# A change to a kernel

A Trainium2 kernel in raw Bass. Each change is traced through the code before it is run; then its result is given, and at the end why.

## The inputs

From the reference program:

~~~python
D_MODEL = 1024
BATCH = 1
SEQ = 512
DEPTH = 1
DEC_BATCH = 8
DEC_SEQ = 8
PAST_LEN = 1024
PAGE_SIZE = 128
SSM_WIDTH = D_MODEL // 2
SSM_GROUP = 16
SSM_GROUPS = SSM_WIDTH // SSM_GROUP
SSM_STATE = 64
N_HEADS = 8
N_KV_HEADS = 2
Q_PER_KV = N_HEADS // N_KV_HEADS
HEAD_DIM = 64
ATTN_WIDTH = N_HEADS * HEAD_DIM
KV_WIDTH = N_KV_HEADS * HEAD_DIM
WINDOW = 128
ROPE_DIM = HEAD_DIM // 4
ROPE_THETA = 500000.0
SPLITS = [SSM_WIDTH, SSM_WIDTH + ATTN_WIDTH, SSM_WIDTH + ATTN_WIDTH + KV_WIDTH,
          SSM_WIDTH + ATTN_WIDTH + 2 * KV_WIDTH, SSM_WIDTH + ATTN_WIDTH + 2 * KV_WIDTH + D_MODEL]
IN_WIDTH = SSM_WIDTH + ATTN_WIDTH + 2 * KV_WIDTH + 2 * D_MODEL
PEER_HEADS = 8
PEER_KEYS = 128
PEER_EXPERTS = PEER_KEYS * PEER_KEYS
PEER_KEY_DIM = 128
PEER_HALF = PEER_KEY_DIM // 2
PEER_TOPK = 16
PEER_BLOCK = 128
ALPHA = (2.0 * DEPTH) ** 0.25
BETA = (8.0 * DEPTH) ** -0.25
LN_EPS = 1e-5
NEG_INF = -1e30
kernel_name = "hybrid_s5_swa_peer_deepnorm_step"
~~~

The reference program's inputs, by name, type and shape:

~~~text
x_prompt: float32 [1, 512, 1024]
x_sample: float32 [8, 8, 1024]
cache_k_win: float32 [1, 8, 128, 2, 64]
cache_v_win: float32 [1, 8, 128, 2, 64]
state_ssm_re: float32 [1, 8, 32, 64]
state_ssm_im: float32 [1, 8, 32, 64]
w_in: float32 [1, 1024, 3328]
b_in: float32 [1, 3328]
ssm_a_re: float32 [1, 32, 64]
ssm_a_im: float32 [1, 32, 64]
ssm_log_dt: float32 [1, 32]
ssm_b_re: float32 [1, 32, 64, 16]
ssm_b_im: float32 [1, 32, 64, 16]
ssm_c_re: float32 [1, 32, 16, 64]
ssm_c_im: float32 [1, 32, 16, 64]
ssm_d: float32 [1, 512]
w_glu: float32 [1, 512, 2048]
b_glu: float32 [1, 2048]
attn_sinks: float32 [1, 8]
w_attn_up: float32 [1, 512, 1024]
w_out: float32 [1, 1024, 1024]
ln1_g: float32 [1, 1024]
ln1_b: float32 [1, 1024]
peer_wq: float32 [1, 1024, 1024]
peer_k1: float32 [1, 8, 128, 64]
peer_k2: float32 [1, 8, 128, 64]
peer_u: float32 [1, 16384, 1024]
peer_v: float32 [1, 16384, 1024]
ln2_g: float32 [1, 1024]
ln2_b: float32 [1, 1024]
~~~

## The kernel

This version passes the check below. Parts that the changes do not touch are left out, as marked.

~~~python
import math
from contextlib import ExitStack
import numpy as np
import concourse.bass as bass
from concourse import mybir
F32, U32 = mybir.dt.float32, mybir.dt.uint32
ALU, ACT = mybir.AluOpType, mybir.ActivationFunctionType
AX = mybir.AxisListType.X
DM, SEQ, NSEQ, STEP, PAST = 1024, 512, 8, 8, 1024
SSM, G, GC, NS = 512, 32, 16, 64
NH, NKV, HD, WIN, ROPE = 8, 2, 64, 128, 16
HP = NH // NKV
NE, KEYS, TOPK, HALF = 16384, 128, 16, 64
# ... lines 14 to 18 left out
TILES = [(0, 64)] + [(64 + 128 * j, 128) for j in range(4)]
# ... lines 20 to 23 left out
ORDER = [1, 0, 2, 3, 4]
PIECES = 8
LATER_PIECES = 6
EARLY = 72
U_PLACES = ([0, 1, 2, 3, 4, 5, 10], [0, 1, 2, 3, 10, 11], [0, 1, 2, 3] + list(range(6, 12)))
V_PLACES = ([0, 1, 2, 3, 4, 5, 6, 7, 8], [0, 1, 2, 3, 4, 5], [0, 1, 2, 3, 4, 5] + list(range(9, 15)))
V_LAG = {1: 4, 0: 4, 2: 4, 3: 4, 4: 8}
LAST_BY_VECTOR = 8
SPREAD = 184
CHOSEN_FROM, CHOSEN_TO = 50, 112
COST = {"top": (5.0, 0), "choose": (4.6, 0), "index": (5.0, 0), "sc": (0, 2.5), "s": (4.1, 1.0), "p": (2.8, 0), "pt": (0, 1.4),
        "pv": (0.4, 1.6), "qkv": (2.4, 10.3), "turn": (0, 1.2), "gs": (0, 5.5), "ga": (0, 5.5), "merge": (2.2, 8.2), "wo": (0, 3.5), "wo_last": (0, 7.0), "drain_wo": (0.7, 0),
        "ln": (6.2, 0), "xt": (0, 1.3), "wq": (0.3, 5.5), "fold": (0, 0), "wait": (4.0, 0), "final": (7.0, 0)}
DOT, V_BY_VECTOR, V_BY_TENSOR = 1.31, 1.29, 1.95
SLOT, LANDING, IN_FLIGHT = 2.6, 4.0, 4
VECTOR_BEHIND = {"qkv": 2, "s": 1, "p": 1, "pv": 1, "merge": 2, "drain_wo": 1, "ln": 1}
# ... lines 40 to 46 stand in the diff
          ("cc", 2 * GP * GC), ("k12", NH * KEYS), ("maskp", 2 * WIN),
          ("h0", 2 * GP * NSEQ), ("dskip", G * GC), ("masks", 2 * (WIN + 64)), ("rope", 5 * ROPE), ("bgs", 8), ("bga", 8), ("bglu", 16),
          ("sinkp", NH), ("sinks", NKV), ("iota", TOPK), ("bqkv", 768)]
SM, _c = {}, 0
for _n, _w in _SMALL:
    SM[_n] = (_c, _c + _w)
    _c += _w
SMC = _c
def n_slots(t):
    return 64 if t == 0 else 128
def choices(t):
    return CHOICES.get(t, [(0, 4), (4, 8)])
def part_of(t, h):
    return next(p for p, (h0, h1) in enumerate(choices(t)) if h0 <= h < h1)
def chosen(t, p):
    return sum(len(choices(o)) for o in ORDER[:ORDER.index(t)]) + p + 1
def schedule():
    gates = lambda m: [("gs", 0, m), ("ga", 0, m)]
    s = [("tables",), ("u",), ("ut",), ("uc",), ("qkv", 0), ("ca", 0), ("qkv", 1), ("ca", 1), ("wt",),
         ("turn", 0), ("turn", 1), ("ws",), ("rec",), ("k", 0), ("k", 1),
         ("ss",)] + gates(0) + gates(1) + gates(2) + gates(3)
    s += [("pvs",), ("s", 0, 0), ("p", 0, 0)] + gates(4) + gates(5) + [("pt", 0, 0), ("pv", 0, 0), ("s", 0, 1), ("p", 0, 1)] + gates(6) + gates(7)
# ... lines 69 to 78 stand in the diff
    for n in range(1, len(parts)):
# ... lines 80 to 87 stand in the diff
            mix.append(first[n])
    for m in range(8):
        mix += [[("gs", 1, m)], [("ga", 1, m)], [("merge", 1, m)]]
    mix += [[("wo", k)] for k in range(8)]
    mix += [[("drain_wo", 2, 0), ("drain_wo", 2, 1), ("wo_last", 4, 0)], [("ln", 2)], [("wo_last", 4, 1)]]
    mix += [[("drain_wo", 3, 0), ("drain_wo", 3, 1)], [("ln", 3)], [("drain_wo", 4, 0), ("drain_wo", 4, 1), ("xt", 2)], [("ln", 4)], [("xt", 3)]]
    mix += [[("wait",)], [("xt", 4)], [("wait",)]] + [[("wq", 1, h)] for h in range(8)]
    mix += [[("sc", 2, 0), ("sc", 2, 1)], [("wait",)]] + [[("top", 2, h)] for h in range(2)] + [[("choose", 2, 0)], [("index", 2, 0)]]
    tops = [[("top", 0, h)] for h in range(4)] + [[("choose", 0, 0), ("sc", 0, 1)], [("index", 0, 0)]]
    tops += [[("top", 0, h)] for h in range(4, 8)] + [[("choose", 0, 1)], [("index", 0, 1), ("fold",)]]
    cost = lambda entry: sum(sum(COST[i[0]]) for i in entry)
    rate = sum(cost(e) for e in mix + tops) / SPREAD
    slots, placed = 0, 0.0
    for t in ORDER[:2]:
        for c in range(n_slots(t) // HALF_STEP):
            s.append(("peer", t, c))
            if c == 1 and t != ORDER[0]:
                s.append(("final", ORDER[0]))
            for k in range(HALF_STEP):
# ... lines 107 to 110 left out
                while mix and placed + sum(map(cost, entries)) + cost(mix[0]) / 2 <= rate * slots:
                    entries.append(mix.pop(0))
# ... lines 113 to 116 left out
    assert not mix and not tops
    late = [[("top", 2, 2)], [("top", 2, 3), ("sc", 2, 2)], [("choose", 2, 1)], [("index", 2, 1)]]
    late += [[("top", 2, h)] for h in range(4, 8)] + [[("choose", 2, 2)], [("index", 2, 2)]]
    for t in ORDER[2:]:
        s.append(("banks", t))
        nxt = [("sc", t + 1, 0), ("sc", t + 1, 1)] + [("top", t + 1, h) for h in range(4)] + [("choose", t + 1, 0), ("index", t + 1, 0)]
        nxt += [("top", t + 1, h) for h in range(4, 8)] + [("choose", t + 1, 1), ("index", t + 1, 1)]
        for c in range(n_slots(t) // HALF_STEP):
            s.append(("peer", t, c))
            if c == 1:
                s.append(("final", ORDER[ORDER.index(t) - 1]))
# ... lines 128 to 133 left out
    s.append(("final", ORDER[-1]))
    return s
def mixer_first(items):
    out, held = [], None
    for item in items:
# ... lines 139 to 146 left out
def half_steps_behind(items, lag):
    out, held, begun, between = [], [], False, False
    for item in items:
# ... lines 150 to 169 left out
def rows_on_vector(items):
    steps = [(t, c) for t in ORDER[:2] for c in range(n_slots(t) // HALF_STEP)]
    load = []
    for engine, order in enumerate((half_steps_behind(items, VECTOR_BEHIND), mixer_first(items))):
        sums, n = [0.0] * (len(steps) + 1), -1 + engine
        for item in order:
            if item[0] == "peer" and item[1] not in ORDER[:2]:
# ... lines 177 to 197 left out
    ns = n_slots(ORDER[-1])
    return out | {(ORDER[-1], k) for k in range(ns - LAST_BY_VECTOR + 1, ns, 2)}
def item_jobs(item):
# ... lines 201 to 236 left out
    if k == "wo":
        return [(("wo", t, hf), "D", [(1, "wo", i) for i in range(8)]) for t in (2, 3) for hf in range(2)] if a[0] == 0 else []
    if k == "wo_last":
        return [(("wo", *a), "D", [(a[0] > 1, "wo", i) for i in range(8)])]
    if k == "xt":
        return [(("xt", a[0], hf), "A", []) for hf in range(2)]
    if k == "wq":
        return [(("wq", *a), "A", [(a[0], "wq", a[1])])]
    if k in ("wqf", "wql"):
        return [((k, *a), "A", [(0, "wq", a[0])])]
    if k == "sc":
        return [(("sc", a[0], side, a[1]), "S", []) for side in range(2)]
    if k == "last":
        return [(("po", a[0], hf), "P", []) for hf in range(2)]
    return []
class Plan:
    def __init__(self):
        self.items = schedule()
# ... lines 255 to 261 stand in the diff
            kinds[item[0]] = kinds.get(item[0], 0) + 1
            self.index[item] = kinds[item[0]]
            for key, who, pieces in item_jobs(item):
                if key[0] == "po":
                    bank = 6 + key[2]
                elif key[0] == "sc":
                    bank = key[2] + (4 if key[3] == 0 or key[1] < 2 else 2)
                elif at < scores:
                    bank, turn = turn % 8, turn + 1
                else:
                    bank, turn = turn % 4, turn + 1
# ... lines 273 to 282 left out
            if item[0] == "top" and item[2] + 1 == choices(item[1])[part_of(*item[1:])][1]:
                scores_read += 2
            self.passed[item] = (n, counts["D"], counts["A"], scores_read)
def hybrid_step(nc, io):
    plan = Plan()
    pieces = plan.pieces
    slot_of, nth_of, before_in_slot, holds = {}, {}, {}, {}
    ahead, late = [(0, "wq", h) for h in range(AHEAD)], [(1, "wo", i) for i in (6, 7)]
    for i, p in enumerate(pieces):
        slot = PIECES + ahead.index(p) if p in ahead else PIECES + AHEAD + late.index(p) if p in late else \
# ... lines 293 to 297 left out
    with ctx:
        def sb(name, shape, dt=F32):
            return ctx.enter_context(nc.sbuf_tensor(name, shape, dt))
        def sem(name):
            return ctx.enter_context(nc.semaphore(name))
# ... lines 303 to 306 left out
        R = sb("region", [128, 31944])
# ... lines 308 to 310 left out
        stat = sb("stat", [128, 80])
# ... lines 312 to 322 left out
        def view(at, *dims):
            v = R[:, at:at + math.prod(dims)]
            if len(dims) == 2:
                v = v.rearrange("p (a b) -> p a b", a=dims[0])
            if len(dims) == 3:
                v = v.rearrange("p (a b c) -> p a b c", a=dims[0], b=dims[1])
            if len(dims) == 4:
                v = v.rearrange("p (a b c d) -> p a b c d", a=dims[0], b=dims[1], c=dims[2])
            return v
# ... lines 332 to 352 left out
        def P_of(j, kv):
            return Pg[(2 if kv else 1) if j else 0]
        PTg = [view(3328, 2, 4, 128), view(28800, 2, 4, 128)]
        kc, vc = view(23296, NSEQ, WIN), view(23296 + 1024, NSEQ, WIN)
        sg = view(11008, 2, 8, 192)
        gateg = [view(2304, 2, 1, 192), view(23936, 2, 3, 384)]
        partg = [view(2688, 2, 192), view(30848, 2, 384)]
        mTg = [view(23296, KT, 192), view(27776, KT, 384)]
        q2P0, q2B = view(23296, NH, WIN), view(23936, NH, 384)
        def q2T(t, h):
            if t > 1:
                return q2B[:, h, rel(t):rel(t) + TILES[t][1]]
            if t == 1 and h < AHEAD:
                return view(2304 + 128 * h, 128)
            if t == 1 and h > 4:
                return view(25472 + 128 * (h - 5), 128)
            return q2P0[:, h, :] if t else hgT[:, h // 2, 64 * (h % 2):64 * (h % 2) + 64]
        ln1, ln2 = view(11008, 2, DM), view(18176, 2, DM)
        x1 = [view(a, DM) for a in (0, 1024, 15104, 16128, 17152)]
        early_rows = [view(15104 + 1024 * i, DM) for i in range(5)]
        ring_u = [view(5888 + 1024 * i, DM) for i in range(4)] + early_rows[0:2] + [wring[:, i, :] for i in (0, 1, 2, 3, 6, 7)]
        ring_v = [view(a, DM) for a in (9984, 20224, 21248, 22272)] + [disc[:, 0:DM], small[:, SM["h0"][0]:SM["h0"][0] + DM]] + \
                 early_rows[2:5] + [wring[:, 4 + i, :] for i in range(2)] + [view(27008 + 1024 * i, DM) for i in range(4)]
        late_place = [view(23936 + 1024 * i, 1024) for i in range(2)]
        def weights(p):
            return wring[:, slot_of[p], :] if slot_of[p] < PIECES else late_place[slot_of[p] - PIECES - AHEAD] if p[0] else \
                ring_v[AHEAD_PLACES + slot_of[p] - PIECES]
        diag = small[:, SM["bb"][0]:SM["cc"][1]].rearrange("p (a b) -> p a b", a=DIAGS)
        cand = view(13056, TOPK, TOPK)
        eq = view(13056, NH * TOPK // 2, TOPK)
        acc = view(14080, DM)
        scr = view(2048, 256)
        v16, i16f = view(2304, 2, NH, TOPK), view(2560, 2, NH, TOPK)
        top = view(2816, NH, TOPK)
        posf, ef = view(2944, 2, NH * TOPK), view(3200, 2, NH * TOPK)
        gts, gtf = view(3456, 2, 128), view(3712, 64)
        hdot, hact, aact = view(3776, 2, 128), view(4032, 2, 128), view(4288, 2, 128)
        i16 = view(4544, 2, NH, TOPK).bitcast(U32)
        pos = view(4800, NH, TOPK).bitcast(U32)
        pos2 = view(4928, 2, NH * TOPK).bitcast(U32)
        idx, idxf = view(5184, 2, 128).bitcast(U32), view(5440, 64).bitcast(U32)
# ... lines 394 to 396 left out
        filled = sem("bank_filled")
        drained = {"D": sem("bank_drained_by_vector"), "A": sem("bank_drained_by_scalar"), "S": sem("scores_read_by_vector"),
                   "P": sem("row_sums_read_by_vector")}
        w_here = [sem(f"weights_in_slot{i}") for i in range(PIECES + AHEAD + 2)]
        small_in, xT_in, caches_in, x_in, ln_in = (sem(n) for n in ("small_in", "xT_in", "caches_in", "x_in", "ln_in"))
        tables_in = sem("ssm_parameters_in")
        xT2_in, x2_in, ln2_in = sem("xT2_in"), sem("x2_in"), sem("ln2_in")
        vstep, astep, pstep = sem("vector_step"), sem("scalar_step"), sem("gpsimd_step")
        tables_ready = sem("ssm_tables_ready")
        toep_zero = sem("toeplitz_zeroed")
        kernel_ready = sem("impulse_response_ready")
        toep_in = sem("toeplitz_placed")
        states_ready, later_states = sem("chunk_states_ready"), sem("later_chunk_states_ready")
        roped = sem("rotary_done")
        scored = sem("scores_masked")
        expd_s = sem("exponentials_ready")
        inverse_s = sem("inverse_sums_ready")
        probs = sem("probabilities_ready")
        sig = sem("gates_ready")
        merged = sem("merged_part_ready")
        var_s, std_s = sem("variance_ready"), sem("deviation_ready")
# ... lines 418 to 424 stand in the diff
        dots, v_used, v_used_d = sem("u_dot_done"), sem("v_rows_used"), sem("v_rows_used_by_vector")
        act_s, a_s, diag_s = sem("gelu_ready"), sem("activation_ready"), sem("diagonal_ready")
        y_s, y_out = sem("y_tile_ready"), sem("y_stored")
        kv_out, ssm_out, win_out = sem("kv_stored"), sem("ssm_stored"), sem("cached_window_stored")
        block = ctx.enter_context(nc.Block())
        def wait_item(eng, item):
            f, d, a, sc = plan.passed[item]
            eng.wait_ge(filled, f)
            eng.wait_ge(drained["D"], d)
            eng.wait_ge(drained["A"], a)
            if sc:
                eng.wait_ge(drained["S"], sc)
# ... lines 437 to 441 left out
        for t in ORDER:
# ... lines 443 to 447 left out
        class Ring:
            def __init__(self, places):
                self.place, self.nth, self.before, holds = [], [], [], {}
                for q in range(len(on_dve)):
                    part, first = (0, 0) if q < EARLY else (1, EARLY) if q < slot_base[2] else (2, slot_base[2])
                    p = places[part][(q - first) % len(places[part])]
# ... lines 454 to 461 left out
        def _(sp):
            xv = io["xT"].rearrange("(k p) n -> p k n", p=128)
            sp.dma_start(xT[:, :, 0:192], xv[:, :, 0:192]).then_inc(xT_in, 16)
            for i, p in enumerate(pieces):
# ... lines 466 to 473 left out
                if p == (1, "gs", 5):
                    wait_item(sp, ("sc", 0, 1))
# ... lines 476 to 479 left out
                    for t in GROUPS[1]:
                        t0, tn = TILES[t]
                        sp.dma_start(x1[t][0:tn, :], io["x"][t0:t0 + tn, :]).then_inc(x2_in, 16)
# ... lines 483 to 486 left out
        def _(pool):
# ... lines 488 to 517 left out
            nc.gpsimd.tensor_tensor(st1, H[:, :, :, 0:NSEQ], a8[:, 0].unsqueeze(3).broadcast_to([128, 2, GP, NSEQ]), ALU.mult).then_inc(pstep, 1)
            nc.gpsimd.tensor_tensor(st2, H[:, 1::-1, :, 0:NSEQ], a8[:, 1].unsqueeze(3).broadcast_to([128, 2, GP, NSEQ]),
# ... lines 520 to 526 left out
            for t in GROUPS[0]:
                t0, tn = TILES[t]
                pool.dma_start(x1[t][0:tn, :], io["x"][t0:t0 + tn, :]).then_inc(x_in, 16)
            wait_item(pool, ("merge", 0, 7))
            pool.dma_start(ln1, io["lnp"].rearrange("p (a b) -> p a b", a=4)[:, 0:2, :]).then_inc(ln_in, 16)
            wait_item(pool, ("ht",))
            def place(q):
                t = next(t for t in ORDER[::-1] if slot_base[t] <= q)
                return t, q - slot_base[t], idxf if t == 0 else idx[:, ORDER.index(t) % 2, :]
            def u_row(q):
# ... lines 537 to 541 left out
                for p, (h0, h1) in enumerate(choices(t)):
                    if t and k == TOPK * h0:
                        pool.wait_ge(idx_s, chosen(t, p))
# ... lines 545 to 552 left out
            def v_row(q):
# ... lines 554 to 556 left out
                elif v_at.place[q] in range(AHEAD_PLACES, AHEAD_PLACES + AHEAD):
                    pool.wait_ge(filled, plan.filled[("wql", AHEAD - 1)])
                pool.indirect_dma_start(ring_v[v_at.place[q]], None, io["pv"],
                                        bass.IndirectOffsetOnAxis(ind[:, k:k + 1], 0)).then_inc(g_v[v_at.place[q]], 16)
            for t in ORDER:
                first, end = slot_base[t], slot_base[t] + n_slots(t)
                for q in range(first, end):
                    u_row(q)
                    if q - V_LAG[t] >= first:
# ... lines 566 to 569 left out
        def _(pe):
# ... lines 571 to 763 left out
            def do_wo(k):
                if k == 0:
                    after(("up", 1, 7))
                w = arrived(1, "wo", k)
                for t in (2, 3):
                    for hf in range(2):
                        b = enter(("wo", t, hf)) if k == 0 else bank[plan.bank[("wo", t, hf)]]
                        last = mm(b[:, :], mTg[1][:, k, rel(t):rel(t) + 128], w[:, 512 * hf:512 * hf + 512], start=k == 0, stop=k == KT - 1)
                        if k == KT - 1:
                            last.then_inc(filled, 1)
            def do_wo_last(t, hf):
                g, tn = group(t), TILES[t][1]
                after(("up" if g else "gl", g, 7))
                b = enter(("wo", t, hf))
                for k in range(KT):
                    w = arrived(g, "wo", k)
                    last = mm(b[0:tn, :], mTg[g][:, k, rel(t):rel(t) + tn], w[:, 512 * hf:512 * hf + 512], start=k == 0, stop=k == KT - 1)
# ... lines 781 to 788 stand in the diff
                        last = tr(b[:, 128 * i:128 * i + tn], x1[t][0:tn, 128 * k:128 * k + 128], ident[0:tn, 0:tn])
                    last.then_inc(filled, 1)
            def do_wq(g, h):
                c0, cn = COLS[g]
                after(("xt", GROUPS[g][-1], 1))
                b = enter(("wq", g, h))
                w = arrived(g, "wq", h).rearrange("p (k n) -> p k n", k=8)
                for k in range(KT):
                    last = mm(b[:, 0:cn], w[:, k, :], xT[:, k, c0:c0 + cn], start=k == 0, stop=k == KT - 1)
                last.then_inc(filled, 1)
            def do_wqf(h):
                after(("xt", 1, 1))
                b = enter(("wqf", h))
                w = arrived(0, "wq", h).rearrange("p (k n) -> p k n", k=8)
                for k in range(KT):
                    last = mm(b[:, 0:128], w[:, k, :], xT[:, k, 64:192], start=k == 0, stop=k == KT - 1)
                last.then_inc(filled, 1)
            def do_wql(h):
                after(("xt", 0, 1))
                b = enter(("wql", h))
                w = arrived(0, "wq", h).rearrange("p (k n) -> p k n", k=8)
                for k in range(KT):
                    last = mm(b[:, 0:64], w[:, k, :], xT[:, k, 0:64], start=k == 0, stop=k == KT - 1)
                last.then_inc(filled, 1)
# ... lines 813 to 819 stand in the diff
                    rows = slice(64 * side, 64 * side + 64)
                    b = enter(("sc", t, side, i))
                    for h in range(h0, h1):
                        last = mm(b[0:tn, 128 * (h - h0):128 * (h - h0) + 128], q2T(t, h)[rows], k12[rows, h, :],
                                  start=True, stop=True)
                    last.then_inc(filled, 1)
            def weigh(t, slots):
                tn, ns, base = TILES[t][1], n_slots(t), slot_base[t]
                for k in slots:
                    q = base + k
# ... lines 830 to 850 left out
            here = {"u": do_u, "ut": do_ut, "uc": do_uc, "wt": do_wt, "k": do_k, "ws": do_ws, "y": do_y, "ht": do_ht, "qkv": do_qkv,
                    "turn": do_turn, "ss": do_ss, "pvs": do_pvs, "s": do_s, "pt": do_pt, "pv": do_pv, "gs": do_gs, "ga": do_ga, "ups": do_ups, "merge": do_merge,
                    "wo": do_wo, "wo_last": do_wo_last, "xt": do_xt, "wq": do_wq, "wqf": do_wqf, "wql": do_wql, "sc": do_sc, "peer": do_peer, "last": do_last}
            for item in mixer_first(plan.items):
# ... lines 855 to 857 left out
        def _(dve):
            V = nc.vector
            steps = [0]
            def step(ins):
                steps[0] += 1
                ins.then_inc(vstep, 1)
                dve.wait_ge(vstep, steps[0])
# ... lines 865 to 871 left out
            def cmul(out, x, y, t1, t2):
                n = x.shape[2]
                step(V.tensor_tensor(t1, x, y[:, 0:1, :].broadcast_to([128, 2, n]), ALU.mult))
                step(V.tensor_tensor(t2, x[:, 1::-1, :], y[:, 1:2, :].broadcast_to([128, 2, n]), ALU.mult))
# ... lines 876 to 880 left out
            def small_tables():
# ... lines 882 to 885 left out
                step(V.scalar_tensor_tensor(out=w, in0=a_, scalar=1.0 / 256, in1=cx[:, 7, 0:1, :].broadcast_to([128, 2, GP]),
# ... lines 887 to 902 left out
                step(V.tensor_tensor(wk, a_, tb[:, 1:2, :].broadcast_to([128, 2, GP]), ALU.mult))
# ... lines 904 to 907 left out
                def over_c(x):
                    return x.unsqueeze(2).broadcast_to([128, GP, GC])
# ... lines 910 to 921 left out
                step(V.tensor_copy(a8[:, 0], pw[:, 0:1, :, 8].broadcast_to([128, 2, GP])))
                step(V.tensor_scalar(a8[:, 1, 0, :], pw[:, 1, :, 8], -1.0, None, ALU.mult))
                step(V.tensor_copy(a8[:, 1, 1, :], pw[:, 1, :, 8]))
            def outer(out0, out1, x, powers, hf, n, sign):
                g = slice(8 * hf, 8 * hf + 8)
                t1, t2 = T1[:, :, 0:n, :], T2[:, :, 0:n, :]
                X = [x[:, r, g, :].unsqueeze(2).broadcast_to([128, 8, n, GC]) for r in range(2)]
                Q = [powers[r][:, g, :].unsqueeze(3).broadcast_to([128, 8, n, GC]) for r in range(2)]
# ... lines 930 to 937 left out
            def do_tables():
# ... lines 939 to 942 left out
                step(V.tensor_copy(H[:, :, :, 0:NSEQ], s("h0", 2, GP, NSEQ)))
# ... lines 944 to 948 left out
            def do_k(hf):
# ... lines 950 to 952 left out
                step(V.tensor_tensor(eye_d[0:GC], s("dskip", G, GC)[0:GC], ident[0:GC, 0:GC].unsqueeze(1).broadcast_to([GC, G, GC]), ALU.mult))
# ... lines 954 to 968 left out
            def do_qkv(t):
# ... lines 970 to 978 left out
                cos, sin = (rope[0:tn, t, r, :].unsqueeze(1).broadcast_to([tn, 10, 8]) for r in range(2))
# ... lines 980 to 986 left out
            def softmax_begin(scores, sink, width, st):
                mx, ex = (stat[:, 8 * i:8 * i + width] for i in range(2))
                step(V.tensor_reduce(mx, scores, AX, ALU.max))
# ... lines 990 to 992 left out
            def softmax_end(n, scores, width, st):
                ex, sm, rs = (stat[:, 8 * i:8 * i + width] for i in range(1, 4))
                dve.wait_ge(expd_s, n)
                step(V.tensor_reduce(sm, scores, AX, ALU.add))
                step(V.tensor_tensor(sm, sm, ex, ALU.add))
                V.reciprocal(rs, sm).then_inc(inverse_s, 1)
                dve.wait_ge(inverse_s, n)
            masks, maskp = s("masks", 2, WIN + 64), s("maskp")
            def do_ss():
# ... lines 1002 to 1006 left out
                sk = stat[:, 60:64]
                step(V.tensor_copy(sk.rearrange("p (a b) -> p a b", a=2), s("sinks").unsqueeze(2).broadcast_to([128, 2, 2])))
# ... lines 1009 to 1018 left out
            def do_s(j, kv):
                P = P_of(j, kv)
                for hf in range(2):
# ... lines 1022 to 1025 left out
                    if j == 0:
                        step(V.memset(o[:, :, 0:128], NEG))
                        drain(("s", j, kv, hf), V.scalar_tensor_tensor(
                            out=o[:, :, 128:256], in0=b[:, :].rearrange("p (a n) -> p a n", a=2)[:, :, 128:256], scalar=HD ** -0.5,
                            in1=maskp[:, 128:256].unsqueeze(1).broadcast_to([128, 2, 128]), op0=ALU.mult, op1=ALU.add))
                    else:
                        drain(("s", j, kv, hf), V.scalar_tensor_tensor(
                            out=o, in0=b[:, :].rearrange("p (a n) -> p a n", a=2), scalar=HD ** -0.5,
                            in1=maskp.unsqueeze(1).broadcast_to([128, 2, 256]), op0=ALU.mult, op1=ALU.add))
# ... lines 1035 to 1046 left out
            def do_merge(g, m):
# ... lines 1048 to 1051 left out
                gt, q = gateg[g][:, m % 2, :, :], partg[g]
                s_gate, a_gate = (gt[:, 0], gt[:, 1]) if g else (sg[:, 0, m], sg[:, 1, m])
                b = full(("gl", g, m))
                dve.wait_ge(drained["A"], plan.drained[("gb", g, m)][1])
                half = V.scalar_tensor_tensor(out=q[:, 0], in0=b[:, 0:cn], scalar=s("bglu")[:, m:m + 1], in1=gt[:, 2 if g else 0],
                                              op0=ALU.add, op1=ALU.mult)
                if g == 0:
                    step(half)
                    step(V.tensor_tensor(q[:, 0], q[:, 0], s_gate, ALU.mult))
                    drain(("gl", g, m), V.tensor_tensor(mTg[g][:, m, :], q[:, 0], a_gate, ALU.add))
                    return
                drain(("gl", g, m), half)
                step(V.tensor_tensor(q[:, 0], q[:, 0], s_gate, ALU.mult))
                b = full(("up", g, m))
# ... lines 1066 to 1076 stand in the diff
                step(V.reciprocal(stat[0:tn, 78:79], stat[0:tn, 79:80]))
                for hf in range(2) if halves else ():
                    a = slice(512 * hf, 512 * hf + 512)
                    step(V.scalar_tensor_tensor(out=r[:, a], in0=r[:, a], scalar=mv[:, 0:1], in1=ln[0:tn, 0, a], op0=ALU.subtract, op1=ALU.mult))
                    V.scalar_tensor_tensor(out=out[:, a], in0=r[:, a], scalar=stat[0:tn, 78:79], in1=ln[0:tn, 1, a],
                                           op0=ALU.mult, op1=ALU.add).then_inc(halves, 1)
                if halves:
                    return
                step(V.scalar_tensor_tensor(out=r, in0=r, scalar=mv[:, 0:1], in1=ln[0:tn, 0, :], op0=ALU.subtract, op1=ALU.mult))
                return V.scalar_tensor_tensor(out=out, in0=r, scalar=stat[0:tn, 78:79], in1=ln[0:tn, 1, :], op0=ALU.mult, op1=ALU.add)
            def wo_half(t, hf):
                tn, half = TILES[t][1], slice(512 * hf, 512 * hf + 512)
                b = full(("wo", t, hf))
                drain(("wo", t, hf), V.scalar_tensor_tensor(out=x1[t][0:tn, half], in0=x1[t][0:tn, half], scalar=ALPHA,
                                                            in1=b[0:tn, :], op0=ALU.mult, op1=ALU.add))
# ... lines 1092 to 1102 stand in the diff
                    steps[0] += 1
                    ins.then_inc(vstep, 1)
                    return steps[0]
                def done_with(n):
                    dve.wait_ge(vstep, n)
                sides, part = range(2), part_of(t, h)
                h0, h1 = choices(t)[part]
                sc = [full(("sc", t, side, part))[0:tn, 128 * (h - h0):128 * (h - h0) + 128] for side in sides]
                va, vb = ([v16[0:tn, side, h, c:c + 8] for side in sides] for c in (0, 8))
                ia, ib = ([i16[0:tn, side, h, c:c + 8] for side in sides] for c in (0, 8))
                left = [scr[0:tn, 128 * side:128 * side + 128] for side in sides]
                best = [begun(V.max(out=va[side], in_=sc[side])) for side in sides]
                for side in sides:
                    done_with(best[side])
                    begun(V.max_index(out=ia[side], in_max=va[side], in_values=sc[side]))
                out = []
                for side in sides:
                    ins = V.match_replace(out=left[side], in_to_replace=va[side], in_values=sc[side], imm_value=-3.0e38)
                    if h == h1 - 1:
# ... lines 1122 to 1125 left out
                for side in sides:
                    if h == h1 - 1:
                        dve.wait_ge(drained["S"], plan.drained[("sc", t, side, part)][1])
# ... lines 1129 to 1135 left out
                sums = begun(V.tensor_tensor(cand[0:tn], v16[0:tn, 0, h, :].unsqueeze(2).broadcast_to([tn, TOPK, TOPK]),
                                             v16[0:tn, 1, h, :].unsqueeze(1).broadcast_to([tn, TOPK, TOPK]), ALU.add))
# ... lines 1138 to 1140 left out
                done_with(begun(V.max(out=top[0:tn, h, 0:8], in_=cd)))
                replaced = begun(V.match_replace(out=rest, in_to_replace=top[0:tn, h, 0:8], in_values=cd, imm_value=-3.0e38))
                begun(V.max_index(out=pos[0:tn, h, 0:8], in_max=top[0:tn, h, 0:8], in_values=cd))
                done_with(replaced)
                step(V.max(out=top[0:tn, h, 8:16], in_=rest))
                step(V.max_index(out=pos[0:tn, h, 8:16], in_max=top[0:tn, h, 8:16], in_values=rest))
            def lookup(t, part, side):
                tn = TILES[t][1]
                h0, h1 = choices(t)[part]
                nh, nk, heads, half = h1 - h0, TOPK * (h1 - h0), slice(h0, h1), slice(TOPK * h0, TOPK * h1)
                same = eq[0:tn, 0:nk]
                of_heads = same.rearrange("p (h k) a -> p h k a", h=nh)
                step(V.tensor_tensor(same, posf[0:tn, side, half].unsqueeze(2).broadcast_to([tn, nk, TOPK]),
                                     s("iota")[0:tn].unsqueeze(1).broadcast_to([tn, nk, TOPK]), ALU.is_equal))
                step(V.tensor_tensor(of_heads, of_heads, i16f[0:tn, side, heads].unsqueeze(2).broadcast_to(
                                     [tn, nh, TOPK, TOPK]), ALU.mult))
                step(V.tensor_reduce(ef[0:tn, side, half], same, AX, ALU.add))
            def do_choose(t, part):
                n, tn = ORDER.index(t), TILES[t][1]
                h0, h1 = choices(t)[part]
                nh, heads, half = h1 - h0, slice(h0, h1), slice(TOPK * h0, TOPK * h1)
                gt = gts[0:tn, n % 2, half].rearrange("p (h k) -> p h k", h=nh)
                p64 = pos[0:tn, heads].rearrange("p h k -> p (h k)")
                V.tensor_tensor(gt, top[0:tn, heads], top[0:tn, heads, 0:1].broadcast_to([tn, nh, TOPK]), ALU.subtract).then_inc(sc_s, 1)
                step(V.tensor_scalar(pos2[0:tn, 0, half], p64, 4, None, ALU.logical_shift_right))
                step(V.tensor_scalar(pos2[0:tn, 1, half], p64, 15, None, ALU.bitwise_and))
                step(V.tensor_copy(posf[0:tn, :, half], pos2[0:tn, :, half]))
                step(V.tensor_copy(i16f[0:tn, :, heads], i16[0:tn, :, heads]))
                lookup(t, part, 0)
            def do_index(t, part):
                n, tn = ORDER.index(t), TILES[t][1]
                h0, h1 = choices(t)[part]
                nh, half = h1 - h0, slice(TOPK * h0, TOPK * h1)
                gt = gts[0:tn, n % 2, half].rearrange("p (h k) -> p h k", h=nh)
# ... lines 1175 to 1187 stand in the diff
                return slot_base[t] // STEP_SLOTS + c + 1
            def gated(t, c):
                n = ORDER.index(t)
                gt = gtf if t == 0 else gts[:, n % 2, :]
                dve.wait_ge(act_s, groups_to(t, c))
                k = slice(STEP_SLOTS * c, STEP_SLOTS * c + STEP_SLOTS)
                V.tensor_tensor(aact[:, n % 2, k], hact[:, n % 2, k], gt[:, k], ALU.mult).then_inc(a_s, 1)
            def add_row(t, k):
                n, q = ORDER.index(t), slot_base[t] + k
                if not on_dve[q]:
# ... lines 1198 to 1200 left out
                if t > 1 and not any(on_dve[slot_base[t]:q]):
                    step(V.tensor_scalar(acc, x1[t], ALPHA, None, ALU.mult))
# ... lines 1203 to 1211 left out
            def do_peer(t, c):
                n, base = ORDER.index(t), slot_base[t]
# ... lines 1214 to 1217 left out
                for k in range(HALF_STEP * c, HALF_STEP * c + HALF_STEP):
                    q = base + k
                    dve.wait_ge(g_u[u_at.place[q]], 16 * u_at.nth[q])
                    V.tensor_tensor_reduce(out=ring_u[u_at.place[q]], in0=ring_u[u_at.place[q]], in1=first_banks[:, :] if t > 1 else x1[t], scale=1.0, scalar=0.0,
                                           op0=ALU.mult, op1=ALU.add, accum_out=hdot[:, n % 2, k:k + 1]).then_inc(dots, 1)
                    if k >= STEP_SLOTS:
                        if k % STEP_SLOTS == 0:
                            gated(t, k // STEP_SLOTS - 1)
                        if t != ORDER[-1]:
                            add_row(t, k - STEP_SLOTS)
            def do_last(t):
                gated(t, n_slots(t) // STEP_SLOTS - 1)
                for k in range(n_slots(t) - (LAST_BY_VECTOR if t == ORDER[-1] else STEP_SLOTS), n_slots(t)):
                    add_row(t, k)
            def do_final(t):
# ... lines 1233 to 1235 left out
                for hf in range(2):
                    half = slice(512 * hf, 512 * hf + 512)
                    if t == ORDER[-1]:
                        dve.wait_ge(v_used_d, by_dve[-1])
                        drain(("po", t, hf), V.tensor_tensor(x1[t][0:tn, half], acc[:, half], bank[6 + hf][0:tn, :], ALU.add))
                        continue
                    drain(("po", t, hf), V.scalar_tensor_tensor(out=x1[t][0:tn, half], in0=x1[t][0:tn, half], scalar=ALPHA,
                                                                in1=bank[6 + hf][0:tn, :], op0=ALU.mult, op1=ALU.add))
                if t == ORDER[-1]:
                    layer_norm(x1[t][0:tn, :], x1[t][0:tn, :], tn, ln2, y_s)
                    return
                layer_norm(x1[t][0:tn, :], x1[t][0:tn, :], tn, ln2).then_inc(y_s, 1)
            here = {"tables": do_tables, "ca": do_ca, "k": do_k, "rec": do_rec, "qkv": do_qkv, "ss": do_ss, "pvs": do_pvs,
                    "s": do_s, "p": do_p, "pv": do_pv, "ups": do_ups, "merge": do_merge, "drain_wo": do_drain_wo, "ln": do_ln, "top": do_top, "choose": do_choose,
                    "index": do_index,
                    "peer": do_peer, "last": do_last, "final": do_final}
            for item in half_steps_behind(plan.items, VECTOR_BEHIND):
# ... lines 1253 to 1255 left out
        def _(act):
            S = nc.scalar
            steps = [0]
            def step(ins):
                steps[0] += 1
                ins.then_inc(astep, 1)
                act.wait_ge(astep, steps[0])
# ... lines 1263 to 1341 left out
            def exponentials(n, scores, width):
                act.wait_ge(scored, n)
                S.activation(stat[:, 8:8 + width], stat[:, 8:8 + width], ACT.Exp)
                for i in range(width):
                    last = S.activation(scores[:, i, :], scores[:, i, :], ACT.Exp, bias=stat[:, i:i + 1])
                last.then_inc(expd_s, 1)
            def scaled(n, scores, width):
                act.wait_ge(expd_s, n)
                act.wait_ge(inverse_s, n)
                for i in range(width):
                    last = S.activation(scores[:, i, :], scores[:, i, :], ACT.Copy, scale=stat[:, 24 + i:25 + i])
# ... lines 1353 to 1366 left out
            def do_pt(j, kv):
                n, PT = plan.items.index(("pt", j, kv)), PTg[group(j + 1)]
                act.wait_ge(filled, max(plan.filled[k] for k in (("so",), *[("o", *i[1:]) for i in plan.items[:n] if i[0] == "pv"])))
# ... lines 1370 to 1396 left out
            def deviation(tn):
                norms[0] += 1
                S.activation(stat[0:tn, 48:49], ident[0:tn, 0:1], ACT.Sqrt)
                act.wait_ge(var_s, norms[0])
                S.activation(stat[0:tn, 79:80], stat[0:tn, 78:79], ACT.Sqrt).then_inc(std_s, 1)
            def do_ln(t):
                deviation(TILES[t][1])
            def do_xt(t):
                t0, tn = TILES[t]
                for hf in range(2):
                    b = full(("xt", t, hf))
                    drain(("xt", t, hf), copy(xT[:, 4 * hf:4 * hf + 4, t0:t0 + tn], b[:, :].rearrange("p (k n) -> p k n", k=4)[:, :, 0:tn]))
            def do_wq(g, h):
                if h == 0 or (g == 0 and h == AHEAD):
                    wait_item(act, ("ln", GROUPS[g][-1]))
# ... lines 1412 to 1415 left out
            def do_wqf(h):
                b = full(("wqf", h))
                drain(("wqf", h), copy(q2T(1, h), b[:, 0:128]))
            def do_wql(h):
                b = full(("wql", h))
                drain(("wql", h), copy(q2T(0, h), b[:, 0:64]))
            def do_choose(t, part):
                n, tn = ORDER.index(t), TILES[t][1]
                h0, h1 = choices(t)[part]
                half = slice(TOPK * h0, TOPK * h1)
                act.wait_ge(sc_s, chosen(t, part))
                S.activation(gts[0:tn, n % 2, half], gts[0:tn, n % 2, half], ACT.Exp).then_inc(sce_s, 1)
# ... lines 1428 to 1434 stand in the diff
                    copy(bank[hf], x1[t][:, half]).then_inc(x1_banks, 1)
# ... lines 1436 to 1441 stand in the diff
                act.dma_start(gtf[64:128, :], gts[0:64, n % 2, 64:128]).then_inc(fold_in, 16)
                act.dma_start(x1[0][64:128, :], x1[0][0:64, :]).then_inc(fold_in, 16)
            diag_slot = []
            def groups_to(t, c):
                return slot_base[t] // STEP_SLOTS + c + 1
            def diagonals(t, slots):
                n, tn, base = ORDER.index(t), TILES[t][1], slot_base[t]
                eye = s("fold") if t == 0 else ident
                act.wait_ge(a_s, groups_to(t, slots[0] // STEP_SLOTS))
                for k in slots:
# ... lines 1452 to 1459 left out
            def do_peer(t, c):
                n, base = ORDER.index(t), slot_base[t]
# ... lines 1462 to 1471 left out
            def do_final(t):
                t0, tn = TILES[t]
                deviation(tn)
                act.wait_ge(y_s, ORDER.index(t) + 1)
                if t != ORDER[-1]:
                    act.dma_start(io["y"][t0:t0 + tn, :], x1[t][0:tn, :]).then_inc(y_out, 16)
                    return
                act.dma_start(io["y"][t0:t0 + tn, 0:512], x1[t][0:tn, 0:512]).then_inc(y_out, 16)
                act.wait_ge(y_s, ORDER.index(t) + 2)
                act.dma_start(io["y"][t0:t0 + tn, 512:1024], x1[t][0:tn, 512:1024]).then_inc(y_out, 16)
            here = {"tables": do_tables, "u": do_u, "ut": do_ut, "uc": do_uc, "wt": do_wt, "k": do_k, "ws": do_ws, "y": do_y, "ht": do_ht,
                    "turn": do_turn, "ss": do_ss, "pvs": do_pvs, "s": do_s, "p": do_p, "pt": do_pt, "gs": do_gs, "ga": do_ga, "merge": do_merge,
                    "ln": do_ln, "xt": do_xt, "wq": do_wq, "wqf": do_wqf, "wql": do_wql, "choose": do_choose, "fold": do_fold, "banks": do_banks, "peer": do_peer, "last": do_last,
                    "final": do_final}
            for item in half_steps_behind(plan.items, {"turn": 1, "s": 1, "p": 1, "pt": 1, "gs": 1, "ga": 1, "merge": 1, "ln": 1, "xt": 1, "wq": 1}):
# ... lines 1487 to 1494 left out
def packed_inputs(I):
# ... lines 1496 to 1506 left out
    wo, wpq = kmaj(f("w_out")), kmaj(f("peer_wq"))
    cols = lambda w, m: w[:, :, 128 * m:128 * m + 128]
    cut = {"u": lambda i: cols(wu, i), "q": lambda i: wq[:, 2 * i:2 * i + 2], "kv": lambda i: wkv[:, 4 * i:4 * i + 4],
# ... lines 1510 to 1512 left out
           "wo": lambda i: wo[:, i], "wq": lambda i: cols(wpq, i)}
# ... lines 1514 to 1522 left out
    for t, (t0, tn) in enumerate(TILES):
# ... lines 1524 to 1528 left out
    for hf in range(2):
        b, st = 4 * hf + row // 32, row % 8
        masks[:, hf, :WIN][st[:, None] < np.arange(WIN)[None, :]] = 0.0
        new = np.arange(64)[None, :]
        masks[:, hf, WIN:][(new // 8 == b[:, None]) & (new % 8 <= st[:, None])] = 0.0
    rep = lambda v: np.broadcast_to(v, (128, v.size))
# ... lines 1535 to 1539 left out
    parts = {
        "ident": np.eye(128, dtype=np.float32), "fold": np.tile(np.eye(64, dtype=np.float32), (2, 1)),
        "are": pairs(f("ssm_a_re")), "aim": pairs(f("ssm_a_im")),
        "ldt": pairs(np.broadcast_to(f("ssm_log_dt")[:, None], (G, NS))),
# ... lines 1544 to 1546 left out
        "maskp": maskp, "masks": masks, "rope": rope, "h0": np.stack([pairs(re), pairs(im)], 1),
        "bu": per(bu), "bgs": per(bgs), "bga": per(bga), "bglu": per(f("b_glu")),
        "sinkp": rep(sinks), "sinks": sink_rows, "dskip": rep(f("ssm_d")), "iota": rep(np.arange(TOPK, dtype=np.float32)),
# ... lines 1550 to 1557 left out
    return {k: np.ascontiguousarray(v) for k, v in out.items()}
OUTS = {"y": (TOK, DM), "kwp": (WIN, 128), "vwp": (WIN, 128), "kws": (NSEQ, WIN, 128), "vws": (NSEQ, WIN, 128),
        "ssm": (128, 2 * GP * (1 + NSEQ))}
def kernel(**inputs):
# ... lines 1562 to 1565 left out
    for name, a in packed_inputs(inputs).items():
        arrays["in_" + name] = a
        io[name] = nc.dram_tensor("in_" + name, a.shape, mybir.dt.from_np(a.dtype), kind="ExternalInput").ap()
    for name, shape in OUTS.items():
# ... lines 1570 to 1577 left out
~~~

## The check

Each version is built for the chip and then run in the instruction-level simulator with its race detector on. The run must end, and the outputs must be finite and agree with the reference within bounds. A version can fail by a data race, a semaphore race, a deadlock, NaN or inf, wrong values, a read of memory that it has not written, or a refusal by the build. The simulator fills memory that was never written with NaN and refuses most reads of bytes that still belong to an earlier tile. The race detector takes semaphore waits and drains, with what follows from them, as order. Queue order serves between TensorE's matmuls and transposes, except in the row-tile case below; on another engine it does not order a compute instruction's write after an earlier compute instruction's read, whatever the distance. It also counts as data races, when nothing orders them, two engines on one PSUM bank and 32-partition quadrant, reads included; two matmuls from different row tiles of one tiling mode into one bank and quadrant; and two Pool instructions in which different Q7 cores both read or both write the same 16 partitions, the cores being counted from each operand's start partition. A wait on an engine's compute instruction covers its earlier compute instructions. Most reads of SBUF or PSUM bytes last written under another tensor's name are refused, padding included.

## Change 1, to the kernel above

~~~diff
--- before.py
+++ after.py
@@ -40,7 +40,7 @@
 DIAGS = 8
 STEP_SLOTS = 4
 HALF_STEP = 2
-CHOICES = {1: [(0, 2), (2, 4), (4, 8)], 2: [(0, 2), (2, 4), (4, 8)]}
+CHOICES = {1: [(0, 1), (1, 4), (4, 8)], 2: [(0, 2), (2, 4), (4, 8)]}
 AHEAD = 2
 AHEAD_PLACES = 7
 _SMALL = [("bu", 4), ("ident", 128), ("fold", 64), ("are", GP), ("aim", GP), ("ldt", GP), ("bb", 2 * GP * GC),
@@ -69,10 +69,10 @@
     s += [("pt", 0, 1), ("pv", 0, 1)] + [("ups", 0, m) for m in range(8)] + [("y", 0), ("y", 1), ("ht",)]
     s += [("merge", 0, m) for m in range(8)]
     wo = lambda t, hf: [("wo_last", t, hf), ("drain_wo", t, hf)]
-    s += wo(1, 0) + wo(1, 1) + [("ln", 1), ("wo_last", 0, 0), ("xt", 1)] + [("wqf", h) for h in range(AHEAD)] + [("sc", 1, 0), ("wo_last", 0, 1)]
-    s += [("top", 1, 0), ("top", 1, 1), ("choose", 1, 0), ("index", 1, 0), ("drain_wo", 0, 0), ("drain_wo", 0, 1), ("ln", 0), ("xt", 0)] + [("wql", h) for h in range(AHEAD)]
+    s += wo(1, 0) + wo(1, 1) + [("ln", 1), ("wo_last", 0, 0), ("xt", 1), ("wqf", 0), ("sc", 1, 0), ("wqf", 1), ("wo_last", 0, 1)]
+    s += [("top", 1, 0), ("choose", 1, 0), ("index", 1, 0), ("drain_wo", 0, 0), ("drain_wo", 0, 1), ("ln", 0), ("xt", 0)] + [("wql", h) for h in range(AHEAD)]
     s += [("wq", 0, 2), ("wq", 0, 3), ("sc", 1, 1)] + [("wq", 0, h) for h in range(4, 8)]
-    first = [[("top", 1, 2)], [("top", 1, 3)], [("choose", 1, 1), ("sc", 1, 2)], [("index", 1, 1)]]
+    first = [[("top", 1, 1)], [("top", 1, 2)], [("top", 1, 3)], [("choose", 1, 1), ("sc", 1, 2)], [("index", 1, 1)]]
     first += [[("top", 1, h)] for h in range(4, 8)] + [[("choose", 1, 2)], [("index", 1, 2), ("sc", 0, 0)]]
     parts = [(j, kv) for j in range(1, 4) for kv in range(2)]
     attention = [[("qkv", 2)], [("qkv", 3)], [("qkv", 4)], [("turn", 2), ("turn", 3), ("turn", 4)], [("s", *parts[0])], [("p", *parts[0]), ("s", *parts[1])]]
@@ -80,8 +80,8 @@
         attention.append([("pt", *parts[n - 1]), ("p", *parts[n])])
         attention.append([("pv", *parts[n - 1])] + ([("s", *parts[n + 1])] if n + 1 < len(parts) else []))
     attention += [[("pt", *parts[-1])], [("pv", *parts[-1])]]
-    mix = [first[0], attention[0], first[1], first[2], attention[1], first[3]]
-    first, attention = first[4:], attention[2:]
+    mix = first[:5] + attention[:2]
+    first, attention = first[5:], attention[2:]
     for n, entry in enumerate(attention):
         mix.append(entry)
         if n < len(first):
@@ -255,7 +255,7 @@
         self.on_vector = rows_on_vector(self.items)
         self.filled, self.drained, self.before, self.bank = {}, {}, {}, {}
         self.passed, self.index, self.pieces, self.last_use = {}, {}, [], {}
-        scores = self.items.index(("sc", ORDER[0], 0))
+        scores = self.items.index(("wo_last", 0, 1))
         scores_read = 0
         last, n, counts, turn, kinds = {}, 0, {"D": 0, "A": 0, "S": 0, "P": 0}, 0, {}
         for at, item in enumerate(self.items):
@@ -418,7 +418,8 @@
         x1_s = sem("x1_tile_ready")
         x1_banks = sem("x1_tile_in_first_banks")
         sc_s, sce_s = sem("top_scores_ready"), sem("top_exponentials_ready")
-        idx_s = sem("expert_indices_ready")
+        idx_s, norm_s = sem("expert_indices_ready"), sem("gates_normalised")
+        x1_half = sem("first_x1_tile_half_ready")
         fold_in = sem("folded_sample_in")
         g_u = [sem(f"u_rows_in{i}") for i in range(len(ring_u))]
         g_v = [sem(f"v_rows_in{i}") for i in range(len(ring_v))]
@@ -781,8 +782,11 @@
                 last.then_inc(filled, 1)
             def do_xt(t):
                 tn = TILES[t][1]
-                pe.wait_ge(x1_s, plan.index[("ln", t)])
+                if t != ORDER[0]:
+                    pe.wait_ge(x1_s, plan.index[("ln", t)] - 1)
                 for hf in range(2):
+                    if t == ORDER[0]:
+                        pe.wait_ge(x1_half, hf + 1)
                     b = enter(("xt", t, hf))
                     for i in range(4):
                         k = 4 * hf + i
@@ -813,7 +817,7 @@
             def do_sc(t, i):
                 g, tn = group(t), TILES[t][1]
                 h0, h1 = choices(t)[i]
-                for h in (h1 - 2, h1 - 1):
+                for h in range(max(h0, h1 - 2), h1):
                     after(("wqf", h) if t == 1 and h < AHEAD else ("wq", g, h))
                 k12 = s("k12", NH, KEYS)
                 for side in range(2):
@@ -1066,11 +1070,13 @@
                 step(V.tensor_tensor(q[:, 1], b[:, 0:cn], a_gate, ALU.mult))
                 drain(("up", g, m), V.tensor_tensor(mTg[g][:, m, :], q[:, 0], q[:, 1], ALU.add))
             norms = [0]
-            def layer_norm(out, r, tn, ln, halves=None):
+            def half_stats(r, tn, hf):
+                step(V.bn_stats(stat[0:tn, 64 + 6 * hf:70 + 6 * hf], r[:, 512 * hf:512 * hf + 512]))
+            def layer_norm(out, r, tn, ln, halves=None, stats=True):
                 norms[0] += 1
                 st, mv = stat[0:tn, 64:76], stat[0:tn, 76:78]
-                for hf in range(2):
-                    step(V.bn_stats(st[:, 6 * hf:6 * hf + 6], r[:, 512 * hf:512 * hf + 512]))
+                for hf in range(2) if stats else ():
+                    half_stats(r, tn, hf)
                 step(V.bn_aggr(mv, st))
                 V.tensor_scalar(stat[0:tn, 78:79], mv[:, 1:2], EPS, None, ALU.add).then_inc(var_s, 1)
                 dve.wait_ge(std_s, norms[0])
@@ -1092,11 +1098,17 @@
             def do_drain_wo(t, hf):
                 dve.wait_ge(x2_in if t > 1 else x_in, 16 * len(GROUPS[group(t)]))
                 wo_half(t, hf)
+                if t == ORDER[0]:
+                    half_stats(x1[t], 128, hf)
             def do_ln(t):
                 dve.wait_ge(ln_in, 16)
                 tn = TILES[t][1]
+                if t == ORDER[0]:
+                    layer_norm(x1[t], x1[t], tn, ln1, x1_half, stats=False)
+                    dve.wait_ge(x1_half, 2)
+                    return
                 layer_norm(x1[t][0:tn, :], x1[t][0:tn, :], tn, ln1).then_inc(x1_s, 1)
-                dve.wait_ge(x1_s, plan.index[("ln", t)])
+                dve.wait_ge(x1_s, plan.index[("ln", t)] - 1)
             def top_keys(t, h):
                 tn = TILES[t][1]
                 def begun(ins):
@@ -1175,13 +1187,14 @@
                 lookup(t, part, 1)
                 step(V.scalar_tensor_tensor(out=ef[0:tn, 0, half], in0=ef[0:tn, 0, half], scalar=float(KEYS), in1=ef[0:tn, 1, half],
                                             op0=ALU.mult, op1=ALU.add))
-                step(V.tensor_copy(idx[0:tn, n % 2, half], ef[0:tn, 0, half]))
+                V.tensor_copy(idx[0:tn, n % 2, half], ef[0:tn, 0, half]).then_inc(idx_s, 1)
+                dve.wait_ge(idx_s, chosen(t, part))
                 dve.wait_ge(sce_s, chosen(t, part))
                 sm, rs = stat[0:tn, 32:32 + nh], stat[0:tn, 40:40 + nh]
                 step(V.tensor_reduce(sm, gt, AX, ALU.add))
                 step(V.reciprocal(rs, sm))
-                V.tensor_tensor(gt, gt, rs.unsqueeze(2).broadcast_to([tn, nh, TOPK]), ALU.mult).then_inc(idx_s, 1)
-                dve.wait_ge(idx_s, chosen(t, part))
+                V.tensor_tensor(gt, gt, rs.unsqueeze(2).broadcast_to([tn, nh, TOPK]), ALU.mult).then_inc(norm_s, 1)
+                dve.wait_ge(norm_s, chosen(t, part))
             def do_top(t, h):
                 top_keys(t, h)
             def groups_to(t, c):
@@ -1428,7 +1441,7 @@
             def do_banks(t):
                 f, d, a, sc = plan.passed[("banks", t)]
                 act.wait_ge(drained["D"], d)
-                act.wait_ge(x1_s, plan.index[("ln", t)])
+                act.wait_ge(x1_s, plan.index[("ln", t)] - 1)
                 act.wait_ge(dots, slot_base[t])
                 for hf in range(2):
                     half = slice(512 * hf, 512 * hf + 512)
@@ -1436,6 +1449,7 @@
             def do_fold():
                 n = ORDER.index(0)
                 act.wait_ge(idx_s, chosen(0, 1))
+                act.wait_ge(norm_s, chosen(0, 1))
                 act.dma_start(idxf[0:64, :], idx[0:64, n % 2, 0:64]).then_inc(fold_in, 16)
                 act.dma_start(idxf[64:128, :], idx[0:64, n % 2, 64:128]).then_inc(fold_in, 16)
                 act.dma_start(gtf[0:64, :], gts[0:64, n % 2, 0:64]).then_inc(fold_in, 16)
~~~

### Trace

1. Hunks in order.
 - `CHOICES[1]`: parts (0,1),(1,4),(4,8) instead of (0,2),(2,4),(4,8). Tile 1's score groups now hold 1, 3 and 4 heads, in banks 4 and 5.
 - Schedule: `("wqf", 0), ("sc", 1, 0), ("wqf", 1), ("wo_last", 0, 1)`. Only `("top", 1, 0)` precedes `choose` of part 0, and `("top", 1, 1)` moves into `first`.
 - `mix`: five entries of `first`, then two of `attention`.
 - Plan: `scores` is now the index of `("wo_last", 0, 1)`, so `wqf 1` keeps `turn % 8`.
 - Semaphores `norm_s` and `x1_half` are added.
 - `do_xt`: tile 1 waits on `x1_half`, other tiles on `x1_s` less one.
 - `do_sc`: the `after` loop starts at `max(h0, h1 - 2)`.
 - `half_stats` and `layer_norm(stats=)`: `stat[64:76]`.
 - `do_drain_wo` and `do_ln`: tile 1's statistics are taken per half, and its norm signals `x1_half`.
 - `do_index`: `idx_s` on the index copy, `norm_s` on the gate product.
 - `do_banks`: `x1_s` less one. `do_fold`: an added `norm_s` wait.

2. Counts for `CHOICES`. Tile 1 has three parts before and after, so `chosen(1,0..2)` = 1, 2, 3 and `chosen(0,0..1)` = 4, 5. `part_of(1,0)` = 0, `part_of(1,1..3)` = 1, `part_of(1,4..7)` = 2. In the pool, `k == TOPK * h0` now meets k = 0, 16, 64, and each waits for its own part. `sc(1,1)` fills columns 0 to 383 of its bank, within the 512 fp32 of one bank. In `top_keys(1,0)`, `h == h1 - 1` is 0 == 0, so the score read is signalled there. The counts close.

3. `do_sc` loop. For `sc(1,0)`, h1 = 1 and the range is (0,), so it waits on `("wqf", 0)`. The old form would have used h = -1. For `sc(1,1)`, h1 = 4 and the range is 2, 3, so it waits on `("wq", 0, 2)` and `("wq", 0, 3)`. Head 1's copy comes earlier on the scalar engine, in plan order. Each copy's data is thus present before its matmul, as far as production goes. Whether the data survives until that read depends on other writers of the bytes, taken in step 5.

4. Banks. `sc(1,0)` takes `key[2] + 4`, which is 4 and 5. `wqf 1` takes `turn % 8`, so it may land on bank 4 or 5 or elsewhere. The `turn` total needs item lists partly left out. If it lands on 4 or 5, its `enter` would follow the reading of scores by `top(1,0)`, which waits only for `sc(1,0)`, issued earlier on TensorE. No cycle shows either way.

5. Where do heads 0 and 1 of tile 1 live, and who else writes there? `if t == 1 and h < AHEAD: return view(2304 + 128 * h, 128)` with `AHEAD = 2`. Head 0 is columns 2304 to 2431 of `R`, head 1 columns 2432 to 2559. The line `v16, i16f = view(2304, 2, NH, TOPK), view(2560, 2, NH, TOPK)` puts `v16` at 2304 to 2559, since 2·8·16 = 256. These are the same columns. `v16[:, side, h, :]` starts at 2304 + 128·side + 16·h. For h = 0 that is 2304 to 2319 for side 0 and 2432 to 2447 for side 1.

6. Is that overlap closed by order? In the old version `sc(1,0)` multiplied heads 0 and 1, so both queries had been consumed before `best = [begun(V.max(out=va[side], in_=sc[side])) for side in sides]` wrote `v16`, because `full(("sc", t, side, part))` precedes it. Now `sc(1,0)` consumes only head 0. Head 1 is written by `drain(("wqf", h), copy(q2T(1, h), b[:, 0:128]))` on ScalarE after `wqf 1`, which TensorE issues after `sc(1,0)`. It is read by `sc(1,1)`, which comes after `wq 2` and `wq 3`, still later.
 Machine trip: TensorE finishes `sc(1,0)`, side 0 then side 1, and raises `filled`. VectorE passes `full` for `sc(1,0)` and runs `V.max` with out = columns 2304..2311 and then 2432..2439, on 128 partitions. Meanwhile TensorE runs `wqf 1` and ScalarE copies into 2432..2559, also on 128 partitions. Both engines write 2432..2439.

7. Does any wait order these two writes? VectorE's wait before `V.max` is for the scores of `sc(1,0)`. The `wqf 1` matmul comes after that in the TensorE stream, so its copy cannot be implied by that wait. ScalarE's copy waits for `wqf 1` to be filled. If its bank is not 4 or 5, nothing printed ties it to `top(1,0)`. If its bank is 4 or 5, `enter` holds the matmul until the score reads are signalled. That would place the first `V.max` before it, but the second eight values `vb` (columns 2440 to 2447 for side 1) are made from `left`, which is the output of the `match_replace` that carries the signal. The `sums` instruction also reads `v16[0:tn, 1, h, :]` after that. Neither is ordered against the copy. The overview page of the Trainium skill says engines run independently and synchronise only through semaphores, so the queues supply no order.

8. Values. If the copy lands first, `V.max` overwrites 16 columns of head 1's query, and `sc(1,1)` multiplies values in the wrong place. If the copy lands last, `cand` is summed from query values. Wrong results follow either way, but the race detector reports the unordered writes as soon as they meet.

9. Norm changes. `half_stats(x1[t], 128, hf)` writes `stat[64:70]` and `[70:76]` through `step` waits, and `bn_aggr` reads 64:76 afterwards. Softmax uses columns 0 to 31 and 60 to 63, and the scalar engine uses 48, 78 and 79, so nothing collides. `layer_norm(..., x1_half, stats=False)` raises `x1_half` once per half. `do_xt(1)` waits 1, then 2, and half 0 holds k = 0..3, columns 0..511. That matches. `x1_s` is raised by the norms of tiles 0, 2, 3 and 4 only, with `index` 2 to 5, so less one gives 1 to 4. Closed.

10. Gates and indices. `idx_s` is raised by the copy into `idx` and then waited for. `norm_s` reaches the same counts 1 to 5 and 2·4 beyond. `gated` runs on VectorE after `do_index`'s `dve.wait_ge(norm_s, chosen(t, part))`. `do_fold` reads `gts` and waits for `norm_s`. Closed by those lines.

11. Forecast. Counts, norm halves and gate semaphores hold. The split of part 0 breaks the reuse of columns 2432 to 2559: ScalarE's head-1 query copy and VectorE's `v16` of head 0 share bytes without order, whichever bank `wqf 1` takes. This is met at the first `top(1,0)`, before any output comparison. The expected first failure is a data race in SBUF; the wrong values would come only behind it.

Verdict before the run: it fails with a data race (chance of passing: 4 in 100).

### Result

The version failed with a data race.

~~~text
RaceCondition: Single-core race (core 0)
WRITE(region) without proper synchronization with prior op READ(region) which is DVE instruction #340, but this WRITE is only synchronized with DVE instructions through #334.
Prior Instruction I-10164 : DVE MatchReplace out=[dt.float32@region_set+2176:[[31944, 128], [1, 128]]] in=[dt.float32@region_set+2432:[[31944, 128], [1, 8]], dt.float32@bank5_set:[[512, 128], [1, 128]]] imm_value=-3e+38  update:S[scores_read_by_vector]++1
Current Instruction I-14313 : ACT Activation wait:S[bank_filled]>=138 out=[dt.float32@region_set+2432:[[31944, 128], [1, 128]]] in=[dt.float32@bank7_set:[[512, 128], [1, 128]], 0, 1, 0] func=ActivationFunctionType.Copy  update:S[bank_drained_by_scalar]++1
~~~

## Trying a fix

Steps 5 to 7 found it: ScalarE's head-1 copy (`region` 2432, bank 7) meets VectorE's `MatchReplace` reading `va` there, #340 against #334. The early `sc(1,0)` exposes `q2T`'s reuse of `v16`. Head 1 needs other columns; `hdot[:, 1, :]`, 3904 to 4031, waits for tile 0.

~~~diff
--- before.py
+++ after.py
@@ -364,5 +364,5 @@
                 return q2B[:, h, rel(t):rel(t) + TILES[t][1]]
             if t == 1 and h < AHEAD:
-                return view(2304 + 128 * h, 128)
+                return view((2304, 3904)[h], 128)
             if t == 1 and h > 4:
                 return view(25472 + 128 * (h - 5), 128)
~~~

Head 1 leaves `v16`; head 0 is consumed before its columns are rewritten. `hdot`'s second half is first written for tile 0, after `top(1,1)` waited for `sc(1,1)`. The old `PTg[0]` content there was read by TensorE before `wqf 1`. Schedule, banks and counts stay. The risk is a left-out user of 3904 to 4031, such as a store, or a fault hidden behind the race, likely in the thinner lead of part 1. Chance of passing: 85 in 100.

The patched version passed the check.

The pass confirms that head 1's query at 3904 to 4031 meets no unordered access that the check reports, and it shows no fault hidden behind the race. The patched version was not run on a chip. The patch cures the fault: the bytes no longer coincide, no wait is added, and the early `("sc", 1, 0)` stays ahead of `("wqf", 1)`. Head 0 may stay at 2304, since `("sc", 1, 0)` consumes it first.

## Why change 1 failed

For compute instructions, two views of `R` may share bytes only while a wait or a drain keeps each use of one before the next write of the other. Before the change both `wqf` items preceded `("sc", 1, 0)`, which multiplied heads 0 and 1, so both copies, and the matmuls that read them, came before the first write of `v16`. The message reports that this order is missing; the Trainium skill's overview calls unsynced concurrent access to the same memory a real hazard, so a chip could read query values as top scores, or lose queries (not run).

The trace in hindsight. The forecast was right. Steps 5 to 7 decided it. The message shows the read by `match_replace` meeting the copy; step 6 named the earlier `V.max` write of the same columns. Step 10 is false in "`norm_s` reaches the same counts 1 to 5 and 2·4 beyond": beyond 5 come 3 + 2 + 2 = 7, ending at 12, because `CHOICES` also gives tile 2 three parts. Step 4's doubt over the bank is settled: it is bank 7, so no score wait covers the copy. Step 8 is too strong in "Wrong results follow either way": a copy that lands after `sums` has read `v16` does no harm that the printed lines show, since `top(1,1)` writes `v16` only after `("sc", 1, 1)` has read head 1. The left-out item lists behind the `turn` total did not carry the verdict.

To carry over. When a change takes an access out of what a wait covered, as the head-1 copy here, check whether its bytes overlap those that another engine uses after that wait, with a write on either side, and whether any other wait or drain still orders the two engines.
